# A change to a kernel

A Trainium2 kernel in raw Bass. Each change is traced through the code before it is run; then its result is given, and at the end why.

## The inputs

From the reference program:

~~~python
D_MODEL = 1024
BATCH = 1
SEQ = 256
DEPTH = 2
D_FF = 2816
NORM_EPS = 1e-6
LRU_WIDTH = 512
LRU_HEADS = 8
LRU_HEAD_DIM = LRU_WIDTH // LRU_HEADS
LRU_CONV_WIDTH = 4
LRU_C = 8.0
MLA_HEADS = 8
QK_NOPE_DIM = 64
QK_ROPE_DIM = 32
V_HEAD_DIM = 64
Q_LORA_RANK = 384
KV_LORA_RANK = 256
ROPE_THETA = 10000.0
Q_BLOCK = 128
CONV_CH = 512
CONV_WIDTH = 31
N_BRANCH = 3
IN_A = 2 * LRU_WIDTH
IN_B = Q_LORA_RANK + KV_LORA_RANK + QK_ROPE_DIM
IN_C = 2 * CONV_CH
IN_G = N_BRANCH * D_MODEL
D_IN = IN_A + IN_B + IN_C + IN_G
MAX_POS_OFFSET = 4096
N_HEADS = 16
HEAD_DIM = 64
ATTN_WIDTH = N_HEADS * HEAD_DIM
DILATED_PATTERNS = ((128, 1), (512, 4), (2048, 16))
N_GROUPS = len(DILATED_PATTERNS)
FOX_Q_BLOCK = 128
ROT_DIM = HEAD_DIM // 4
ROPE_THETA_2 = 500000.0
D_FF_2 = -(-8 * D_MODEL // (3 * 256)) * 256
RMS_EPS = 1e-6
NEG_INF = -1e30
N_MIXERS = 2
N_A_LAYERS = (DEPTH + 1) // 2
N_B_LAYERS = DEPTH // 2
_drawn_inputs = setup_inputs
def setup_inputs(seed=0):
    out = dict(first_inputs(seed))
    for name, value in second_inputs(seed + 1).items():
        if name != "x":
            out[name + "_2"] = value
    return out
def setup_inputs(seed=0):
    import zlib
    import numpy as np
    out = dict(_drawn_inputs(seed))
    spreads = {}
    factors = {'ffn1_norm': 3.658,
     'mix_norm': 2.968,
     'lru_b_gate': 8.0,
     'q_norm': 8.0,
     'kv_norm': 8.0,
     'conv_ln_g': 3.847,
     'conv_ln_b': 3.898,
     'ffn2_norm': 4.258,
     'a_norm_2': 6.989,
     'b_norm_2': 6.551,
     'ffn_norm_2': 2.667,
     'final_norm_2': 2.667}
    for name, (base, spread) in spreads.items():
        noise = np.random.default_rng([zlib.crc32(name.encode()), seed]).standard_normal(out[name].shape)
        drawn = base * np.exp(spread * noise) if base else spread * noise
        out[name] = __import__('jax').numpy.asarray(drawn.astype(out[name].dtype))
    for name, factor in factors.items():
        out[name] = (out[name] * factor).astype(out[name].dtype)
    return out
~~~

## The kernel

This version passes the check below. Parts that the changes do not touch are left out, as marked.

~~~python
from contextlib import ExitStack
import numpy as np
import concourse.bass as bass
from concourse import mybir
F32, F32R, BF16, I32 = mybir.dt.float32, mybir.dt.float32r, mybir.dt.bfloat16, mybir.dt.int32
ACT, ALU = mybir.ActivationFunctionType, mybir.AluOpType
AX = mybir.AxisListType.X
P = 128
S, D, DEPTH = 256, 1024, 2
RB = S // P
KT = D // P
FF = 2816
UNITS = FF // 256
W = 512
SLOT = 2048
LRU, CONV, TAPS, LTAPS = 512, 512, 31, 4
QR, KVR, NOPE, ROPE, VD, MH = 384, 256, 64, 32, 64, 8
QK = NOPE + ROPE
HD, NH, GROUPS, ROT = 64, 16, 3, 16
CONV_DVE = 3
EPS = 1e-6
# ... lines 22 to 28 stand in the diff
             + [x for n in range(4) for x in ((f"q{n}", "act"), (f"k{n}", "act"))] + [(f"m{n}", "split") for n in range(4)])
PAIRS = NH // 2
CHUNKS_OF_PAIR = [(t, g) for t in "qkv" for g in range(GROUPS)]
DIL_COLS = [(pair_, t, g) for pair_ in range(PAIRS) for t, g in CHUNKS_OF_PAIR]
# ... lines 33 to 96 left out
        self.ffn_scale, self.layer = ffn_scale, layer
        self.first, self.final = first, final
        self.next, self.early = None, False
        self.by_residue = self.loads_final_gain = False
        self.slot, self.unit, self.udve, self.uact = at["slot"], at["unit"], at["udve"], at["uact"]
        self.turn, self.thi, self.tdve, self.tact = at["turn"], at["thi"], at["tdve"], at["tact"]
        self.x, self.norm, self.gain, self.ffn, self.mix, self.head = (at[k] for k in ("x", "norm", "gain", "ffn", "mix", "head"))
        self.ring, self.third = at["slot"] % 3, at["slot"] // 3
# ... lines 105 to 112 left out
    for (before, b), (p, after) in zip(phases, phases[1:]):
        after.by_residue = p == "dil"
# ... lines 115 to 123 left out
NVEC = sum(c for _, c in VEC.values())
# ... lines 125 to 129 left out
CHUNKS = [("pb0", W), ("pb1", QR + KVR + ROPE - W), ("g00", W), ("g01", W), ("g20", W), ("g21", W), ("cb0", W), ("cb1", W),
          ("g10", W), ("g11", W)]
CHUNK_NAMES = [name for name, _ in CHUNKS]
ROW_CHUNKS = 8
G_BUFFER = (0, 1, 0, 1, 2, 3)
# ... lines 135 to 141 stand in the diff
            return ctx.enter_context(nc.sbuf_tensor(name, shape, dt))
        def sem(name):
            return ctx.enter_context(nc.semaphore(name))
# ... lines 145 to 151 stand in the diff
        bias = sb("bias", [P, 3, W])
        con = sb("con", [P, NCON])
        identb = sb("identb", [P, P], BF16)
        maskb = sb("maskb", [P, 2 * P + RB * W], BF16)
# ... lines 156 to 161 stand in the diff
        psum = ctx.enter_context(nc.psum_tensor("psum", [P, 8, W], F32))
        def con_(n):
            return con[:, CON[n][0]:CON[n][0] + CON[n][1]]
        def vec_(n, i=0, m=1):
            return vec[:, VEC[n][0] + i:VEC[n][0] + i + m]
        ident = con_("ident")
        at = [0]
        def sm(n):
            at[0] += n
            return small[:, at[0] - n:at[0]]
        ss, rs, rs8, ss4, rs4 = sm(2), sm(2), sm(2), sm(4), sm(4)
# ... lines 173 to 179 stand in the diff
        def region(start, *shape):
            n = int(np.prod(shape))
            a = arena[:, start:start + n]
            if len(shape) == 2:
                a = a.rearrange("p (a b) -> p a b", b=shape[1])
            if len(shape) == 3:
                a = a.rearrange("p (a b c) -> p a b c", b=shape[1], c=shape[2])
            return a
# ... lines 188 to 190 left out
        o_mla = o_conv + 4 * (S + TAPS - 1) + 4 * S + 2 * S
# ... lines 192 to 199 left out
        csq = region(o_conv, 4, S)
        crs = region(o_conv + 1144 + 1024, 2, S)
        ctap = region(o_conv + 1144 + 1024, 2, S)
        qT, kT = region(o_mla, MH, S), region(o_mla + 2048, MH, S)
        v_row = region(o_mla + 4096, RB, LRU)
        pm = [[region(o_mla + 5120 + 384 * b + 128 * rb, (rb + 1) * P) for rb in range(RB)] for b in range(2)]
        ptm = [region(at_, 3 * P) for at_ in (o_mla + 5888, o_mla + 6272)]
# ... lines 207 to 213 stand in the diff
        d_v = [region(6656 + 768 * n, RB, GROUPS * P) for n in range(3)]
        d_p = [region(8960 + W * n, W) for n in range(2)]
        d_pt = [region(9984 + W * n, W) for n in range(2)]
        d_rot = [region(13056 + 128 * n, P) for n in range(4)]
        d_x = region(16384, RB, D)
        x_q, x_k = region(0, RB, NH, HD + 2), region(2112, RB, NH, HD + 2)
        x_v = region(4224, RB, D)
        x_qT, x_kT = region(6272, NH, S), region(10368, NH, S)
        x_p = [[region(14464 + 384 * b + 128 * rb, (rb + 1) * P) for rb in range(RB)] for b in range(2)]
        x_pt = [region(at_, 3 * P) for at_ in (15232, 17856)]
        x_o = region(15616, RB, D)
        x_lf = region(17664, 6, RB * NH)
        x_fT = x_pt[1][0:NH, 0:S]
        rscr = [region(o_junk + 256 * n, RB, MH, 16) for n in range(4)]
        loaded = [sem(f"loaded{r}") for r in range(3)]
# ... lines 229 to 235 stand in the diff
        bias_used = sem("bias_used")
        pos_in, con_in, rest_in = sem("positions_in"), sem("first_constants_in"), sem("other_constants_in")
        ones_made = sem("ones_made")
        x_loaded = [sem(f"x_in{c}") for c in range(2)]
        piece_in, piece_hi, piece_lo = [sem(f"first_piece_in{n}") for n in range(4)], sem("first_piece_hi"), sem("first_piece_lo")
        out_act, out_dve = sem("out_quarter_act"), sem("out_quarter_dve")
        masks_done, trig_act, trig_pool = sem("masks_done"), sem("trig_act"), sem("trig_pool")
        s_in, max_done, exp_done, p_turned = sem("scores_in_psum"), sem("max_done"), sem("exp_done"), sem("p_turned")
        pt_act, pt_dve = sem("pt_out_act"), sem("pt_out_dve")
        pv_done, o_done, item_out = sem("pv_done"), sem("o_row_done"), sem("dil_out_lo")
        p_normed, out_hi = sem("p_normed"), sem("dil_out_hi")
        first_ss = sem("squares_but_the_last")
        rs_turned, rs_moved = sem("rs_by_residue_in_psum"), sem("rs_by_residue")
        gain_made, xg_done = sem("combined_gain"), sem("x_times_final_gain")
        lat_row, lat_ss, lat_r = sem("latent_row"), sem("latent_ss"), sem("latent_r")
        lam_dve, lam_act = sem("lambda_dve"), sem("lambda_act")
        pads, xpad_in, xa_done, gates_in, gates_out = sem("pads"), sem("xpad_in"), sem("xa_done"), sem("gates_in_psum"), sem("gates_out")
        tanh_done, sqrt_done, ya_f, ya_hi, ya_lo = (sem(n) for n in ("tanh_done", "sqrt_done", "ya_row", "ya_hi", "ya_lo"))
        sig_out, conv_done, mean_in, cent_done, sq_done, var_in, vare_done, rstd_done, cnorm_done, csilu_done, yc_hi, yc_lo = (
            sem(n) for n in ("glu_sig", "conv_done", "mean_in_psum", "centred", "sq_done", "var_in_psum", "var_eps",
                             "rstd_done", "conv_normed", "conv_silu", "yc_hi", "yc_lo"))
        rope_q, rope_k, conv_pool = sem("rope_q"), sem("rope_k"), sem("conv_pool")
        ix_done, scan_done = sem("i_times_x"), sem("scan_done")
        g_row_in, g_sig = sem("gate_row"), sem("gate_sig")
        merged_done, bias_scaled, bias_merged = sem("merged_done"), sem("conv_bias_scaled"), sem("conv_bias_merged")
        uk_in = sem("uk_in_psum")
        mla_s, mla_max, mla_exp, mla_rden, mla_normed = (sem(n) for n in ("mla_scores", "mla_max", "mla_exp", "mla_rden", "mla_normed"))
        mla_turned, mla_pt, mla_pv, mla_hi, mla_lo = (sem(n) for n in ("mla_p_turned", "mla_pt_out", "mla_pv", "mla_out_hi", "mla_out_lo"))
        rot_done, fox_act, fox_dve, fox_pe, fox_ones = sem("rot_done"), sem("fox_act"), sem("fox_dve"), sem("fox_c_in_psum"), sem("fox_ones")
        f_copied, f_by_row = sem("f_copied"), sem("f_by_row")
        stored, pool_waits = sem("stored"), sem("pool_waits")
# ... lines 267 to 269 left out
        pair = lambda u: psum[:, 2 * (u % 2):2 * (u % 2) + 2]
# ... lines 271 to 274 left out
        def ring(b, i):
            return (b.ring + i) % 3
        def third(b, i):
            return b.third + (b.ring + i) // 3
        def product_in(eng, b, units, name):
# ... lines 280 to 289 stand in the diff
        def fox_f(rb):
            return psum[:, 5, rb * NH:(rb + 1) * NH]
        def mla_scores(h, rb):
            return psum[:, 6 + h % 2, rb * P:rb * P + (rb + 1) * P]
        def conv_acc(t):
            return psum[:, 4 + t // 2, (t % 2) * S:(t % 2 + 1) * S]
# ... lines 296 to 342 left out
        def _(sp):
            def x_half(c):
                sp.dma_start(x[:, :, c * W:(c + 1) * W], x_in.rearrange("(r p) c -> p r c", p=P)[:, :, c * W:(c + 1) * W]).then_inc(x_loaded[c], 16)
            def first_piece(n):
                sp.dma_start(raw[:, 0, n * W:(n + 1) * W], w_stream[0, :, n * W:(n + 1) * W]).then_inc(piece_in[n], 16)
            sp.dma_start(con[:, 0:FIRST], consts[:, 0:FIRST]).then_inc(con_in, 16)
# ... lines 349 to 353 left out
            for s in range(1, 3):
                sp.dma_start(raw[:, s], w_stream[s]).then_inc(loaded[s], 16)
            sp.dma_start(con[:, FIRST:], consts[:, FIRST:]).then_inc(rest_in, 16)
            sp.dma_start(bf_bc, b_f.partition_broadcast(P)).then_inc(rest_in, 16)
            sp.dma_start(gain_f[:], gains[sum("gain" in COUNTS[p] for p, _ in phases)]).then_inc(rest_in, 16)
            def load(b, i, more=0):
                sp.wait_ge(lo_done, b.slot + more + (i + 1))
                src = w_stream[bass.ds(b.slot + more + (i + 3), 1)].rearrange("a p n -> (a p) n")
                sp.dma_start(raw[:, ring(b, i)], src).then_inc(loaded[ring(b, i)], 16)
            def next_gain(b):
# ... lines 364 to 371 stand in the diff
                if b.first:
                    sp.wait_ge(x_done, b.x + 4)
                    sp.dma_start(vec[:], vecs[bass.ds(b.layer, 1)].rearrange("a p n -> (a p) n")).then_inc(vec_in, 16)
                    sp.dma_start(arena[:, o_mla + 5120:o_mla + 6144],
                                 gate_w[bass.ds(b.layer, 1)].rearrange("a p n -> (a p) n")).then_inc(gw_in, 16)
                if b.loads_final_gain:
                    sp.wait_ge(x_done, b.x + 4)
                    sp.dma_start(gfin, fins[1 if b.final else 0].partition_broadcast(P)).then_inc(fin_in, 16)
# ... lines 380 to 383 left out
            def mix(b):
                chunk_at = (0, 1, 2, 13, 14, 18, 22, 25, 27, 28)
                for i in range(COUNTS["mix"]["slot"]):
                    for c in range(len(CHUNKS)):
                        if chunk_at[c] == i:
                            if c >= 3:
                                if CHUNK_NAMES[c - 3] == "cb0":
                                    sp.wait_ge(bias_scaled, b.mix * 2 + 1)
                                else:
                                    sp.wait_ge(bias_used, b.mix * ROW_CHUNKS + (c - 2))
                            cols = CHUNKS[c][1]
                            src = chunks[bass.ds(b.mix * len(CHUNKS) + c, 1), 0:cols].rearrange("a n -> (a n)")
                            sp.dma_start(bias[:, c % 3, 0:cols], src.partition_broadcast(P)).then_inc(bias_in[c % 3], 16)
# ... lines 397 to 407 left out
            for rb in range(RB):
                sp.wait_ge(out_dve, rb + 1)
                sp.dma_start(out[rb * P:(rb + 1) * P, W:], x[:, rb, W:]).then_inc(stored, 16)
            sp.wait_ge(stored, 16 * 2 * RB)
        @block.scalar
        def _(act):
            def split(b, i, more=0, thirds=0):
                r = ring(b, i + 2)
                act.wait_ge(loaded[r], (third(b, i + 2) + thirds - (ring(b, i + 2) == 0)) * 16 + 16)
                if not (i == 0 and isinstance(more, int)):
                    act.wait_ge(slot_used, b.slot + more + i)
                act.activation(whi[:, r], raw[:, r], ACT.Copy).then_inc(hi_done, 1)
            def first_hi(n):
                act.wait_ge(piece_in[n], 16)
                ins = act.activation(whi[:, 0, n * W:(n + 1) * W], raw[:, 0, n * W:(n + 1) * W], ACT.Copy)
                if n == 3:
                    ins.then_inc(hi_done, 1)
                else:
                    ins.then_inc(piece_hi, 1)
            def norm_hi(b, half):
# ... lines 428 to 431 left out
                for n in (2 * half, 2 * half + 1):
                    act.wait_ge(turned, b.turn + n + 1)
                    for i in range(2):
                        ins = act.activation(in_order(b, xTh[:, 2 * n + i]), by_token(b, tbank(n)[:, i * S:(i + 1) * S]), ACT.Copy,
                                             scale=gain[:, 2 * n + i:2 * n + i + 1])
                    ins.then_inc(thi, 1)
            def squares(b):
                act.wait_ge(x_done, b.x + 4)
# ... lines 440 to 449 left out
            def hi_turns(b, plan, name, dst, gains_=None, at_=None):
                act.wait_ge(turned, b.turn + plan.place(name) + 1)
                src = tbank(plan.place(name)) if at_ is None else bank(at_)
                tiles = dst.shape[1]
                if gains_ is None:
                    act.activation(dst, src[:, 0:tiles * S].rearrange("p (t s) -> p t s", s=S), ACT.Copy).then_inc(thi, 1)
                else:
                    for i in range(tiles):
                        ins = act.activation(dst[:, i], src[:, i * S:(i + 1) * S], ACT.Copy, scale=gains_[i])
                    ins.then_inc(thi, 1)
            def attention(b, heads, h0, groups, p_rows, p_cols, tail=lambda h: None):
                lag = buffers(groups)
                def turned_out(h):
# ... lines 463 to 465 left out
                    if groups == 1:
                        act.activation(p_cols[h % 2], psum[:, 6 + h % 2, 0:3 * P], ACT.Copy).then_inc(pt_act, 1)
                    else:
                        act.activation(p_cols[h % 2][:, 0:groups * P], turned_p(groups, h, 0), ACT.Copy).then_inc(pt_act, 1)
# ... lines 470 to 483 left out
            def ffn(b):
                if not b.early:
# ... lines 486 to 488 left out
                        first_hi(n)
                    act.wait_ge(loaded[1], 16)
                    act.activation(whi[:, 1], raw[:, 1], ACT.Copy).then_inc(hi_done, 1)
                norm_hi(b, 1)
# ... lines 493 to 515 stand in the diff
                    act.activation(msin[:], ang[:, 0].rearrange("p (r n) -> p r n", r=RB), ACT.Sin)
                    act.activation(mcos[:], ang[:, 1].rearrange("p (r n) -> p r n", r=RB), ACT.Sin).then_inc(trig_act, 1)
# ... lines 518 to 526 stand in the diff
                next_norm(b)
                if not b.final:
                    split(b, 3 * UNITS - 1)
            def next_norm(b):
                if b.next:
                    norm_hi(b.next, 0)
            def mix(b):
# ... lines 534 to 545 left out
                act.activation(lt[:, 4:8], lt[:, 0:4], ACT.Exp, scale=-1.0).then_inc(lam_act, 1)
                act.wait_ge(r_done, b.norm + 1)
                def rows(name, dst, scale):
# ... lines 549 to 559 left out
                def tiles(names, dst, func, bias_name, b0, extra=None):
                    for n, name in enumerate(names):
                        act.wait_ge(turned, b.turn + plan.place(name) + 1)
# ... lines 563 to 715 left out
            def dil(b):
# ... lines 717 to 724 left out
                def rows(u):
# ... lines 726 to 760 left out
                for k in range(2 * NDIL):
                    u, half = divmod(k, 2)
# ... lines 763 to 868 left out
        def _(dve):
            TS, TT, STT = dve.tensor_scalar, dve.tensor_tensor, dve.scalar_tensor_tensor
# ... lines 871 to 882 left out
            def norm_lo(b, half):
                for n in (2 * half, 2 * half + 1):
# ... lines 885 to 889 left out
                    ins.then_inc(tdve, 1)
            def lo_turns(b, plan, name, lo, hi, gains_=None, at_=None):
                dve.wait_ge(thi, b.thi + plan.upto(name, "split"))
                src = tbank(plan.place(name)) if at_ is None else bank(at_)
                tiles = lo.shape[1]
                if gains_ is None:
                    TT(lo, src[:, 0:tiles * S].rearrange("p (t s) -> p t s", s=S), hi.bitcast(F32), ALU.subtract).then_inc(tdve, 1)
                else:
                    for i in range(tiles):
                        ins = STT(lo[:, i], src[:, i * S:(i + 1) * S], gains_[i], hi[:, i].bitcast(F32), ALU.mult, ALU.subtract)
                    ins.then_inc(tdve, 1)
            def copy_turn(b, plan, name, dst, parts):
                dve.wait_ge(turned, b.turn + (plan.place(name) + 1))
                dve.tensor_copy(dst, tbank(plan.place(name))[0:parts].rearrange("p (t s) -> p t s", s=S)).then_inc(tdve, 1)
            def log1p(out_, e, z, y, p, plus):
# ... lines 905 to 914 left out
                for k in (13, 11, 9, 7, 5, 3):
                    dve.drain()
                    STT(p, p, 1.0 / k, y, ALU.add, ALU.mult)
                dve.drain()
                STT(p, p, 1.0, z, ALU.add, ALU.mult)
                dve.drain()
                return STT(out_, p, 2.0 * sign, term, ALU.mult, ALU.add)
            def residual(u0, scale, ready, quarters):
# ... lines 923 to 929 stand in the diff
                    cols = slice(c * W, (c + 1) * W)
                    TT(d_x[:, rb, cols], x[:, rb, cols], gfin[:, cols], ALU.mult).then_inc(xg_done, 1)
            def next_norm(b):
                if b.next:
                    norm_lo(b.next, 0)
            def attention(b, heads, h0, groups, p_cols, o_rows, more=lambda h: None):
# ... lines 936 to 943 left out
                def o_out(h):
# ... lines 945 to 949 left out
                    for rb in range(RB):
                        scale = rden[:, rb * NH + h - 7:rb * NH + h + 1].unsqueeze(2).to_broadcast([P, 8, 64])
# ... lines 952 to 970 left out
            def ffn(b):
                if not b.early:
# ... lines 973 to 975 left out
                    dve.sem_inc(x_done, 2)
                    for n in range(1, 4):
                        first_lo(n)
                    dve.wait_ge(hi_done, 2)
                    TT(wlo[:, 1], raw[:, 1], whi[:, 1].bitcast(F32), ALU.subtract).then_inc(lo_done, 1)
# ... lines 981 to 1005 stand in the diff
                h_lo(UNITS - 1)
                if not b.final:
                    split(b, 3 * UNITS - 2)
                def ready(c, rb):
                    if c == 1 and rb == 1:
                        dve.wait_ge(slot_used, b.slot + 3 * UNITS)
                    else:
                        dve.wait_ge(ffn_out, b.ffn * 3 + (2 * c + rb + 1 if b.next else 2 * rb + c + 1))
                def last_rows(c, rb):
                    dve.drain()
                    cols = slice(c * W, (c + 1) * W)
# ... lines 1017 to 1035 stand in the diff
                    split(b, 3 * UNITS - 1)
            def mix(b):
                plan, units, M = Order(MIX_TURNS), Order(MIX_UNITS), b.mix
                done = [0]
# ... lines 1040 to 1256 left out
                ready = lambda c, rb: dve.wait_ge(slot_used, b.slot + 35 + c)
# ... lines 1258 to 1261 left out
            def dil(b):
# ... lines 1263 to 1313 left out
                for k in range(2, 2 * NDIL):
                    u, half = divmod(k, 2)
# ... lines 1316 to 1347 left out
                def ready(c, rb):
                    dve.wait_ge(slot_used, b.slot + k + 3 + c)
# ... lines 1350 to 1359 left out
            def fox(b):
# ... lines 1361 to 1380 left out
                for idx, (t, dst) in enumerate((("q", x_qT), ("q", x_qT), ("k", x_kT), ("k", x_kT))):
                    half = idx % 2
# ... lines 1383 to 1393 left out
                def more(h):
# ... lines 1395 to 1403 left out
                def ready(c, rb):
                    dve.wait_ge(slot_used, b.slot + last + c)
# ... lines 1406 to 1410 left out
            def fin(b):
                for rb in range(RB):
                    dve.wait_ge(r_done, b.norm + rb + 1)
                    dve.drain()
                    TS(x[:, rb, W:], d_x[:, rb, W:], rs[:, rb:rb + 1], None, ALU.mult).then_inc(out_dve, 1)
# ... lines 1416 to 1418 left out
            dve.sem_inc(x_done, 2)
            run_phases(dve, lambda p, b: {"ffn": ffn, "mix": mix, "dil": dil, "fox": fox, "fin": fin}[p](b))
        @block.gpsimd
        def _(pool):
            TS, TT = pool.tensor_scalar, pool.tensor_tensor
            def wait(what, count):
                pool.wait_ge(what, count)
                pool.sem_inc(pool_waits, 1)
            def rms(b):
                wait(ss_done, b.norm * 2 + 2)
                TS(rs, ss, 1.0 / D, EPS, ALU.mult, ALU.add)
# ... lines 1430 to 1435 stand in the diff
                TT(ss_f[:, 0:2], ss8[:, 0:2], ss8[:, 4:6], ALU.add)
                pool.drain()
                TS(rs_f, ss_f[:, 0:2], 1.0 / D, EPS, ALU.mult, ALU.add)
                pool.drain()
                TS(ss_f[:, 2:4], rs_f, EPS * D, None, ALU.mult)
# ... lines 1441 to 1444 left out
                wait(ss_done, b.norm * 2 + 2)
# ... lines 1446 to 1449 left out
                TT(rs, rs, mhalf[:, 0:2], ALU.pow).then_inc(r_done, 1)
# ... lines 1451 to 1458 left out
            def mix(b):
                plan, units, M = Order(MIX_TURNS), Order(MIX_UNITS), b.mix
                wait(trig_act, 1)
                wait(x_done, b.x + 4)
# ... lines 1463 to 1520 left out
            def dil(b):
# ... lines 1522 to 1525 left out
                for u in range(NDIL):
# ... lines 1527 to 1529 left out
                    rows = d_stage[:, u % 2, :, c0:c1].rearrange("p r (h d) -> p r h d", d=HD)
# ... lines 1531 to 1578 left out
            def ffn(b):
# ... lines 1580 to 1593 left out
        def _(pe):
            def use(b, i, kts, cols, hi, lo, ready, dst, start, stop, more=0, order=None, done=None):
                r = ring(b, i)
                first = isinstance(i, int) and isinstance(more, int) and b.slot + more + i == 0
                if not first:
                    pe.wait_ge(lo_done, b.slot + more + (i + 1))
                for n, (kt, at_) in enumerate(kts):
                    if first and n < 3:
                        pe.wait_ge(piece_lo, n + 1)
                    elif first:
                        pe.wait_ge(lo_done, 1)
                    ready(kt)
                    for rb in range(RB):
                        rows = slice(rb * P, (rb + 1) * P)
                        for k, (s, w) in enumerate(((hi, whi), (hi, wlo), (lo, whi))):
                            ins = pe.matmul(dst(rb), s(kt)[:, rows], w[:, r, at_:at_ + cols],
                                            start=start and n == 0 and k == 0, stop=stop and n == len(kts) - 1 and k == 2)
                return ins
            def norm_turn(b, n):
                pe.wait_ge(x_done, b.x + (2 if n < 2 else 4))
                if n >= 2 or b.early:
                    pe.wait_ge(tdve, b.tdve + (n - 1))
# ... lines 1616 to 1619 left out
                ins.then_inc(turned, 1)
# ... lines 1621 to 1623 left out
            def x_ready(b):
                def ready(kt):
                    if kt == 2:
                        norm_turn(b, 2)
                        norm_turn(b, 3)
                    if kt % 2 == 0:
                        pe.wait_ge(tdve, b.tdve + (kt // 2 + 1))
                return ready
            xh, xl = (lambda kt: xTh[:, kt]), (lambda kt: xTl[:, kt])
            never = lambda kt: None
            def busy(n):
                for _ in range(n):
                    pe.matmul(psum[:, 5, 0:P], ones[:], ones[:], start=True, stop=True)
            def ffn(b):
# ... lines 1638 to 1649 stand in the diff
                    for t in range(2):
                        for k, (s, w) in enumerate(((hh, whi), (hh, wlo), (hl, whi))):
                            ins = pe.matmul(pair(c)[:, rb], s[:, t, rows], w[:, r, t * D + c * W:t * D + (c + 1) * W],
                                            start=start and t == 0 and k == 0, stop=stop and t == 1 and k == 2)
                    return ins
                def down(i, j, more=0, first=False):
                    for c in range(2):
# ... lines 1657 to 1689 stand in the diff
                        down_block(before, j - 1, 1, 1).then_inc(slot_used, 1)
                        down_block(last, j, 0, 1, stop=True).then_inc(ffn_out, 1)
                        down_block(last, j, 1, 1, stop=True).then_inc(slot_used, 1)
# ... lines 1693 to 1700 stand in the diff
                    down_block(before, j - 1, 1, 1).then_inc(slot_used, 1)
# ... lines 1702 to 1709 stand in the diff
                last_units()
            def turn(b, plan, name, parts, at_=None):
                t = plan.place(name)
                dst = tbank(t) if at_ is None else bank(at_)
                if t >= 2:
# ... lines 1715 to 1717 left out
                    else:
                        pe.wait_ge(tdve, b.tdve + plan.upto(before, "split", "dve"))
                for col, rows in parts:
                    ins = pe.transpose(dst[0:rows.shape[1], col:col + P], rows, ident)
                ins.then_inc(turned, 1)
            def turns_left(b, plan, name):
                pe.wait_ge(tact, b.tact + plan.upto(name, "act"))
                pe.wait_ge(tdve, b.tdve + plan.upto(name, "split", "dve"))
# ... lines 1726 to 1745 left out
            def attention(b, heads, h0, groups, p_rows, p_cols, q_of, k_of, masks, v_of, before_pv=lambda: None):
# ... lines 1747 to 1768 left out
                def copied(h, rb):
                    if groups > 1 and rb == 1:
                        pe.wait_ge(pt_dve, h + 1)
                    else:
                        pe.wait_ge(pt_act, b.head + (h + 1))
# ... lines 1774 to 1811 left out
            def mix(b):
# ... lines 1813 to 1816 left out
                def with_hooks(hooks, first=never):
                    def ready(kt):
                        first(kt)
                        for go in hooks.get(kt, ()):
                            go()
# ... lines 1822 to 1968 left out
            def dil(b):
# ... lines 1970 to 1973 left out
                def residue_scales():
                    pe.wait_ge(r_done, b.norm + 1)
                    for blk in range(RB):
                        for c in range(2):
                            for rb in range(RB):
                                rows = slice(64 * c + 32 * rb, 64 * c + 32 * rb + 32)
                                ins = pe.matmul(psum[rows, 4, blk:blk + 1], ident[:, 2 * blk + c::4], rs[:, rb:rb + 1], start=True, stop=True)
                    ins.then_inc(rs_turned, 1)
                def scores_of(first):
# ... lines 1983 to 1995 left out
                    rows = [slice(0, HD), slice(HD, 2 * HD)]
# ... lines 1997 to 2009 left out
                def pv(first):
# ... lines 2011 to 2015 left out
                    for n, (g, kb) in enumerate(((0, 0), (0, 1), (1, blk), (2, blk))):
                        for half in range(2):
                            rows = slice(HD * half, HD * half + HD)
# ... lines 2019 to 2090 left out
            def fox(b):
# ... lines 2092 to 2122 left out
                def sums():
                    pe.wait_ge(fox_dve, 2)
                    lf = x_lf[:, 3].rearrange("p (r h) -> p r h", r=RB)
                    pe.matmul(psum[:, 4, 0:NH], con_("upper"), lf[:, 0], start=True, stop=True)
                    pe.matmul(psum[:, 4, NH:2 * NH], con_("upper"), lf[:, 1], start=True, stop=False)
                    pe.matmul(psum[:, 4, NH:2 * NH], ones[:], lf[:, 0], start=False, stop=True).then_inc(fox_pe, 1)
# ... lines 2129 to 2159 left out
                def out(c, k):
                    u = units.place(f"wo{c}")
                    def ready(kt):
                        if kt % 2 == 0:
                            pe.wait_ge(tdve, b.tdve + plan.upto(f"o{kt // 2}", "split", "dve"))
                        if c == 1 and kt == 6:
                            norm_turns(b.next)
# ... lines 2167 to 2185 left out
def weight_slots(a):
# ... lines 2187 to 2190 left out
    def ffn(w1, w2):
        def up(j):
            gu = np.concatenate([w1[:, 256 * j:256 * (j + 1)], w1[:, FF + 256 * j:FF + 256 * (j + 1)]], axis=1)
            yield from unit(gu, 0, W)
# ... lines 2195 to 2244 left out
    first, second = unit(w, 0, W)
# ... lines 2246 to 2255 left out
def shape_constants():
# ... lines 2257 to 2266 left out
    for blk in range(RB):
        q, own = t[blk * P:(blk + 1) * P, None], t[None, blk * P:(blk + 1) * P]
        near = (t[None] <= q) & (q - t[None] <= P)
        seen = [near] + [(own <= q) & ((q - own) % dil == 0) for dil in (4, 16)]
# ... lines 2271 to 2274 left out
    rows = lambda t: t.reshape(RB, P, ROT // 2).transpose(1, 0, 2).reshape(P, -1)
# ... lines 2276 to 2278 left out
def kernel(**inputs):
# ... lines 2280 to 2290 left out
    gains = np.stack([columns(v) for v in norms])
    vecs = np.zeros((DEPTH, P, NVEC), np.float32)
    gate_w = np.zeros((DEPTH, P, 4, 2, P), np.float32)
    chunks = np.zeros((DEPTH, len(CHUNKS), W), np.float32)
# ... lines 2295 to 2317 left out
        chunks[l, 0] = b_in[pb0:pb0 + W]
# ... lines 2319 to 2323 left out
    arrays = {
        "w_stream": stream, "gains": gains, "vecs": vecs, "gate_w": gate_w.reshape(DEPTH, P, -1),
        "chunks": chunks.reshape(-1, W), "b_f": a["b_f_2"][0], "fins": np.stack([a["final_norm"], a["final_norm_2"]]),
        "consts": shape_constants(), "x_in": a["x"][0], "positions": columns(a["positions"][0]),
    }
    arrays = {k: np.ascontiguousarray(v) for k, v in arrays.items()}
# ... lines 2330 to 2335 stand in the diff
~~~

## The check

Each version is built for the chip and then run in the instruction-level simulator with its race detector on. The run must end, and the outputs must be finite and agree with the reference within bounds. A version can fail by a data race, a semaphore race, a deadlock, NaN or inf, wrong values, a read of memory that it has not written, or a refusal by the build. The simulator fills memory that was never written with NaN and refuses most reads of bytes that still belong to an earlier tile.

## Change 1, to the kernel above

~~~diff
--- before.py
+++ after.py
@@ -22,7 +22,7 @@
 NEG = -1e30
 TWO_PI = 2.0 * np.pi
 NORM_TURNS = [(f"norm{b}", "split") for b in range(4)]
-FFN_TURNS = NORM_TURNS + [(f"h{j}.{rb}", "split") for j in range(UNITS) for rb in range(RB)]
+FFN_TURNS = NORM_TURNS
 MIX_TURNS = (NORM_TURNS + [("glu0", "act"), ("glu1", "act"), ("val0", "dve"), ("val1", "dve"), ("lx0", "act"), ("lx1", "act"),
                            ("gelu0", "act"), ("gelu1", "act")]
              + [(f"lat{n}", "split") for n in range(4)]
@@ -135,7 +135,7 @@
 G_ORDER = (0, 1, 4, 5, 2, 3)
 G_PLACE = tuple(G_ORDER.index(n) for n in range(6))
 MPAIRS = MH // 2
-def program(nc, w_stream, gains, vecs, gate_w, chunks, b_f, fins, consts, x_in, positions, out):
+def program(nc, w_stream, gains, vecs, gate_w, chunks, b_f, fins, consts, x_in, positions, out, rs_dram):
     ctx = ExitStack()
     with ctx:
         def sb(name, shape, dt=F32):
@@ -145,7 +145,8 @@
         raw = sb("raw", [P, 3, SLOT])
         whi = sb("whi", [P, 3, SLOT], F32R)
         wlo = sb("wlo", [P, 3, SLOT], F32R)
-        xTh, xTl = sb("xTh", [P, KT, S], F32R), sb("xTl", [P, KT, S], F32R)
+        xT = sb("xT", [P, KT, 2, S], F32R)
+        xTh, xTl = xT[:, :, 0], xT[:, :, 1]
         latT = sb("latT", [P, 2, 5, S], F32R)
         braT = sb("braT", [P, 2, 4, S], F32R)
         x = sb("x", [P, RB, D])
@@ -156,6 +157,7 @@
         ones = sb("ones", [P, P])
         mean_w = sb("mean_w", [P, P])
         vec = sb("vec", [P, NVEC])
+        rs_row = sb("rs_row", [P, S])
         gain, gain_f = sb("gain", [P, KT]), sb("gain_f", [P, KT])
         small = sb("small", [P, 256])
         arena = sb("arena", [P, 22600])
@@ -173,7 +175,7 @@
         mhalf, lsc, lexp, lt = sm(8), sm(4), sm(4), sm(20)
         negmax, den, rden = sm(32), sm(32), sm(32)
         posf, bf_bc = sm(2), sm(NH)
-        rs_res, rs_f, ss8, ss_f = sm(2), sm(2), sm(8), sm(4)
+        rs_res, rs_f, ss8, ss_f, rs_out = sm(2), sm(2), sm(8), sm(4), sm(2)
         posi = sb("posi", [P, RB], I32)
         mcos, msin = sb("mcos", [P, RB, ROPE // 2]), sb("msin", [P, RB, ROPE // 2])
         ang = sb("ang", [P, 4, RB * ROPE // 2])
@@ -207,7 +209,7 @@
         gw = region(o_mla + 5120, 4, 2, P)
         o_junk = o_mla + 6272
         junk = arena[:, o_junk:o_junk + D]
-        f_sg, f_h = region(o_mla, RB, 256), region(o_mla + 512, RB, 256)
+        f_lo, f_g, f_u = region(o_mla, 4, S), region(o_mla + 1024, 2, S), region(o_mla + 1536, 2, S)
         gfin = arena[:, o_g:o_g + D]
         d_stage = region(0, 2, RB, W)
         d_T = [region(2048 + 1536 * n, 6, S) for n in range(3)]
@@ -229,7 +231,9 @@
         hi_done, lo_done, slot_used = sem("hi_done"), sem("lo_done"), sem("slot_used")
         turned, thi, tdve, tact = sem("turned"), sem("turn_hi"), sem("turn_dve"), sem("turn_act")
         x_done, ss_done, r_done = sem("x_done"), sem("ss_done"), sem("r_done")
-        silu_done, h_row, ffn_out = sem("silu_done"), sem("h_row_done"), sem("ffn_out_in_psum")
+        gate_in, low_copied, gate_scaled, up_out = sem("gate_in_psum"), sem("low_halves_copied"), sem("gate_times_rs"), sem("up_out_of_psum")
+        silu_done, h_done, h_hi_done, h_lo_done = sem("silu_done"), sem("h_done"), sem("h_hi_done"), sem("h_lo_done")
+        ffn_out, rs_stored, rs_row_in = sem("ffn_out_in_psum"), sem("rs_stored"), sem("rs_row_in")
         udve, uact = sem("unit_out_dve"), sem("unit_out_act")
         gain_in, vec_in, gw_in, fin_in = sem("gain_in"), sem("vec_in"), sem("gate_w_in"), sem("final_gain_in")
         bias_in = [sem(f"bias_in{r}") for r in range(3)]
@@ -280,10 +284,11 @@
             eng.wait_ge(slot_used, b.slot + units.slots_upto(name))
         def unit_products(eng, b, j):
             eng.wait_ge(slot_used, b.slot + (2 if isinstance(j, int) and j == 0 else j * 3 + 1))
-        def gate_up(b, j):
-            if isinstance(j, int) and j == 0:
-                return pair(0)
-            return psum[:, 4:6]
+        def up_bank(j):
+            return 0 if isinstance(j, int) and j == 0 else 4
+        def up_half(j, part, low):
+            first = up_bank(j) + 2 * part
+            return psum[:, first:first + 2, low * S:(low + 1) * S]
         def h_of(b, j, part):
             t0 = 2 if isinstance(j, int) and j == UNITS - 1 else 0
             return braT[:, part, t0:t0 + 2]
@@ -364,8 +369,15 @@
                 sp.wait_ge(tdve, b.tdve + 4)
                 src = gains[bass.ds(b.gain + 1, 1)].rearrange("a p n -> (a p) n")
                 sp.dma_start(gain[:], src).then_inc(gain_in, 16)
+            def rs_by_column(b):
+                sp.wait_ge(r_done, b.norm + 1)
+                sp.dma_start(rs_dram.rearrange("(p r) -> p r", r=RB), rs).then_inc(rs_stored, 16)
+                sp.wait_ge(rs_stored, b.ffn * 16 + 16)
+                sp.dma_start(rs_row[:], rs_dram.partition_broadcast(P)).then_inc(rs_row_in, 16)
             def ffn(b):
                 for i in range(8):
+                    if i == 3:
+                        rs_by_column(b)
                     load(b, i)
                 if not b.final:
                     next_gain(b)
@@ -493,23 +505,29 @@
                 squares(b)
                 split(b, 0)
                 split(b, 1)
+                def copied(j):
+                    n = b.ffn * UNITS + j
+                    act.wait_ge(gate_in, n + 1)
+                    if not (isinstance(j, int) and j == 0):
+                        act.wait_ge(up_out, n)
+                    act.activation(f_lo[:, 0:2], up_half(j, 0, 1), ACT.Copy).then_inc(low_copied, 1)
+                    unit_products(act, b, j)
+                    act.activation(f_lo[:, 2:4], up_half(j, 1, 1), ACT.Copy).then_inc(low_copied, 1)
                 def silu(j):
-                    unit_products(act, b, j)
-                    for rb in range(RB):
-                        act.activation(f_sg[:, rb], gate_up(b, j)[:, rb, 0:256], ACT.Silu, scale=rs[:, rb:rb + 1]).then_inc(silu_done, 1)
+                    act.wait_ge(gate_scaled, b.ffn * UNITS + j + 1)
+                    act.activation(f_g, f_g, ACT.Silu).then_inc(silu_done, 1)
                 def h_hi(j):
-                    for rb in range(RB):
-                        act.wait_ge(turned, b.turn + j * 2 + (5 + rb))
-                        act.activation(h_of(b, j, 0)[:, :, rb * P:(rb + 1) * P], psum[:, 6 + rb, 0:256].rearrange("p (t s) -> p t s", s=P),
-                                       ACT.Copy).then_inc(thi, 1)
+                    act.wait_ge(h_done, b.ffn * UNITS + j + 1)
+                    act.activation(h_of(b, j, 0), f_u, ACT.Copy).then_inc(h_hi_done, 1)
                 def unit(j, ahead=3):
                     split(b, -1, more=j * 3, thirds=j)
                     h_hi(j - 1)
                     split(b, 0, more=j * 3, thirds=j)
+                    copied(j)
                     silu(j)
                     if ahead == 3:
                         split(b, 1, more=j * 3, thirds=j)
-                act.wait_ge(r_done, b.norm + 1)
+                copied(0)
                 silu(0)
                 if not b.early:
                     act.wait_ge(trig_pool, 1)
@@ -518,9 +536,9 @@
                 with act.Fori(1, UNITS - 1) as j:
                     unit(j)
                 unit(UNITS - 1, ahead=2)
+                h_hi(UNITS - 1)
                 if not b.final:
                     split(b, 3 * UNITS - 2)
-                h_hi(UNITS - 1)
                 if b.next and b.next.by_residue:
                     act.wait_ge(x_done, b.next.x + 2)
                     half_squares(0, 0)
@@ -923,7 +941,8 @@
                 for c, rb in quarters:
                     ready(c, rb)
                     xs = x[:, rb, c * W:(c + 1) * W]
-                    STT(xs, pair(u0 + c)[:, rb], scale, xs, ALU.mult, ALU.add).then_inc(x_done, 1)
+                    by = scale if isinstance(scale, float) else scale[:, rb:rb + 1]
+                    STT(xs, pair(u0 + c)[:, rb], by, xs, ALU.mult, ALU.add).then_inc(x_done, 1)
             def times_final_gain(c):
                 dve.drain()
                 for rb in range(RB):
@@ -981,25 +1000,35 @@
                 norm_lo(b, 1)
                 split(b, 0)
                 split(b, 1)
-                def h_rows(j):
-                    for rb in range(RB):
-                        dve.wait_ge(silu_done, b.ffn * (2 * UNITS) + j * 2 + (rb + 1))
-                        ins = STT(f_h[:, rb], gate_up(b, j)[:, rb, 256:512], rs[:, rb:rb + 1], f_sg[:, rb], ALU.mult, ALU.mult)
-                    ins.then_inc(h_row, 1)
+                def sums(j):
+                    n = b.ffn * UNITS + j
+                    if isinstance(j, int) and j == 0:
+                        dve.wait_ge(rs_row_in, b.ffn * 16 + 16)
+                    dve.wait_ge(low_copied, 2 * n + 1)
+                    TT(f_g, up_half(j, 0, 0), f_lo[:, 0:2], ALU.add)
+                    dve.drain()
+                    by_row = f_g.rearrange("p t (r c) -> p t r c", r=RB)
+                    by = rs_row[:].rearrange("p (c r) -> p r c", r=RB).unsqueeze(1).to_broadcast([P, 2, RB, P])
+                    TT(by_row, by_row, by, ALU.mult).then_inc(gate_scaled, 1)
+                    dve.wait_ge(low_copied, 2 * n + 2)
+                    TT(f_u, up_half(j, 1, 0), f_lo[:, 2:4], ALU.add).then_inc(up_out, 1)
+                def h(j):
+                    dve.drain()
+                    dve.wait_ge(silu_done, b.ffn * UNITS + j + 1)
+                    TT(f_u, f_u, f_g, ALU.mult).then_inc(h_done, 1)
                 def h_lo(j):
-                    for rb in range(RB):
-                        dve.wait_ge(thi, b.thi + j * 2 + (5 + rb))
-                        rows = slice(rb * P, (rb + 1) * P)
-                        TT(h_of(b, j, 1)[:, :, rows], psum[:, 6 + rb, 0:256].rearrange("p (t s) -> p t s", s=P),
-                           h_of(b, j, 0)[:, :, rows].bitcast(F32), ALU.subtract).then_inc(tdve, 1)
+                    dve.wait_ge(h_hi_done, b.ffn * UNITS + j + 1)
+                    TT(h_of(b, j, 1), f_u, h_of(b, j, 0).bitcast(F32), ALU.subtract).then_inc(h_lo_done, 1)
                 def unit(j, ahead=3):
                     split(b, -1, more=j * 3)
                     h_lo(j - 1)
                     split(b, 0, more=j * 3)
-                    h_rows(j)
+                    sums(j)
+                    h(j)
                     if ahead == 3:
                         split(b, 1, more=j * 3)
-                h_rows(0)
+                sums(0)
+                h(0)
                 with dve.Fori(1, UNITS - 1) as j:
                     unit(j)
                 unit(UNITS - 1, ahead=2)
@@ -1017,19 +1046,19 @@
                     TT(d_x[:, rb, cols], x[:, rb, cols], gfin[:, cols], ALU.mult).then_inc(xg_done, 1)
                 if not b.next:
                     dve.wait_ge(fin_in, 32)
-                    residual(0, b.ffn_scale, ready, ((0, 0), (1, 0)))
+                    residual(0, rs_out, ready, ((0, 0), (1, 0)))
                     last_rows(0, 0)
                     last_rows(1, 0)
                     for c in range(2):
-                        residual(0, b.ffn_scale, ready, ((c, 1),))
+                        residual(0, rs_out, ready, ((c, 1),))
                         last_rows(c, 1)
                     return
-                residual(0, b.ffn_scale, ready, ((0, 0), (0, 1)))
+                residual(0, rs_out, ready, ((0, 0), (0, 1)))
                 if b.next and b.next.by_residue:
                     dve.wait_ge(fin_in, 16)
                     times_final_gain(0)
                 next_norm(b)
-                residual(0, b.ffn_scale, ready, ((1, 0), (1, 1)))
+                residual(0, rs_out, ready, ((1, 0), (1, 1)))
                 if b.next and b.next.by_residue:
                     times_final_gain(1)
                 if not b.final:
@@ -1430,6 +1459,7 @@
                 pool.drain()
                 TT(rs, rs, mhalf[:, 0:2], ALU.pow)
                 pool.drain()
+                TS(rs_out, rs, b.ffn_scale, None, ALU.mult)
                 TS(rs8, rs, HD ** -0.5, None, ALU.mult).then_inc(r_done, 1)
             def double_rms(b):
                 wait(first_ss, 2)
@@ -1638,12 +1668,41 @@
                 if not b.early:
                     norm_turns(b)
                     busy(5)
-                def up(i, half, ready=never, more=0, j=1):
-                    ins = use(b, i, [(4 * half + k, k * W) for k in range(4)], W, xh, xl, ready, lambda rb: gate_up(b, j)[:, rb],
-                              half == 0, half == 1, more=more)
+                def up(i, half, j, ready=never, more=0):
+                    r, start = ring(b, i), isinstance(j, int) and j == 0
+                    first = start and half == 0 and not b.early
+                    if not (start or half or (isinstance(j, int) and j == 1)):
+                        pe.wait_ge(up_out, b.ffn * UNITS + j)
+                    if not first:
+                        pe.wait_ge(lo_done, b.slot + more + (i + 1))
+                    if half and not start:
+                        order = [(k, m) for m in range(4) for k in range(4)]
+                    elif start and half == 0 and b.early:
+                        order = [(k, m) for ms in ((0, 1), (2, 3)) for k in range(2) for m in ms] + [(k, m) for k in (2, 3) for m in range(4)]
+                    else:
+                        order = [(k, m) for k in range(4) for m in range(4)]
+                    seen = set()
+                    for k, m in order:
+                        kt = 4 * half + k
+                        if k not in seen:
+                            seen.add(k)
+                            if first and k < 3:
+                                pe.wait_ge(piece_lo, k + 1)
+                            elif first:
+                                pe.wait_ge(lo_done, 1)
+                            ready(kt)
+                        dst, at_ = psum[:, up_bank(j) + m], k * W + m * P
+                        both, high = xT[:, kt].rearrange("p a s -> p (a s)"), xT[:, kt, 0]
+                        if kt == 0:
+                            pe.matmul(dst, whi[:, r, at_:at_ + P], both, start=True, stop=False)
+                        pe.matmul(dst[:, 0:S], wlo[:, r, at_:at_ + P], high, start=False, stop=False)
+                        if kt:
+                            ins = pe.matmul(dst, whi[:, r, at_:at_ + P], both, start=False, stop=kt == KT - 1)
+                            if kt == KT - 1 and m == 1:
+                                ins.then_inc(gate_in, 1)
                     ins.then_inc(slot_used, 1)
                 def down_block(i, j, c, rb, more=0, start=False, stop=False):
-                    pe.wait_ge(tdve, b.tdve + j * 2 + 6)
+                    pe.wait_ge(h_lo_done, b.ffn * UNITS + j + 1)
                     pe.wait_ge(lo_done, b.slot + more + (i + 1))
                     r, rows = ring(b, i), slice(rb * P, (rb + 1) * P)
                     hh, hl = h_of(b, j, 0), h_of(b, j, 1)
@@ -1657,33 +1716,18 @@
                         for rb in range(RB):
                             ins = down_block(i, j, c, rb, more, first)
                     ins.then_inc(slot_used, 1)
-                def turn_h(j):
-                    for rb in range(RB):
-                        pe.wait_ge(tdve, b.tdve + j * 2 + (3 + rb))
-                        for t in range(2):
-                            ins = pe.transpose(psum[:, 6 + rb, t * P:(t + 1) * P], f_h[:, rb, t * P:(t + 1) * P], ident)
-                        ins.then_inc(turned, 1)
                 def unit(j, first=False):
-                    if not first:
-                        pe.wait_ge(h_row, b.ffn * UNITS + j)
-                    up(-1, 0, more=j * 3)
-                    if first:
-                        pe.wait_ge(h_row, b.ffn * UNITS + j)
-                    turn_h(j - 1)
-                    up(0, 1, more=j * 3)
+                    up(-1, 0, j, more=j * 3)
+                    up(0, 1, j, more=j * 3)
                     down(1, j - 1, more=j * 3, first=first)
                 def last_units():
                     j = UNITS - 1
-                    pe.wait_ge(h_row, b.ffn * UNITS + j)
-                    up(3 * j - 1, 0)
-                    turn_h(j - 1)
-                    up(3 * j, 1)
+                    up(3 * j - 1, 0, j)
+                    up(3 * j, 1, j)
                     before, last = 3 * j + 1, 3 * j + 2
                     if not b.next:
                         down_block(before, j - 1, 0, 0)
                         down_block(before, j - 1, 1, 0)
-                        pe.wait_ge(h_row, b.ffn * UNITS + UNITS)
-                        turn_h(j)
                         down_block(before, j - 1, 0, 1)
                         down_block(last, j, 0, 0, stop=True).then_inc(ffn_out, 1)
                         down_block(last, j, 1, 0, stop=True).then_inc(ffn_out, 1)
@@ -1693,8 +1737,6 @@
                         return
                     down_block(before, j - 1, 0, 0)
                     down_block(before, j - 1, 0, 1)
-                    pe.wait_ge(h_row, b.ffn * UNITS + UNITS)
-                    turn_h(j)
                     down_block(before, j - 1, 1, 0)
                     down_block(last, j, 0, 0, stop=True).then_inc(ffn_out, 1)
                     down_block(last, j, 0, 1, stop=True).then_inc(ffn_out, 1)
@@ -1702,8 +1744,8 @@
                     norm_turns(b.next)
                     down_block(last, j, 1, 0, stop=True).then_inc(ffn_out, 1)
                     down_block(last, j, 1, 1, stop=True).then_inc(slot_used, 1)
-                up(0, 0, ready=x_ready(b), j=0)
-                up(1, 1, ready=x_ready(b), j=0)
+                up(0, 0, 0, ready=x_ready(b))
+                up(1, 1, 0, ready=x_ready(b))
                 unit(1, first=True)
                 with pe.Fori(2, UNITS - 1) as j:
                     unit(j)
@@ -2330,6 +2372,7 @@
     nc = bacc.Bacc("TRN2", target_bir_lowering=False, num_devices=1, dynamic_dma_scratch_size=1024)
     args = [nc.dram_tensor(k, v.shape, mybir.dt.from_np(v.dtype), kind="ExternalInput").ap() for k, v in arrays.items()]
     args.append(nc.dram_tensor("out", (S, D), F32, kind="ExternalOutput").ap())
+    args.append(nc.dram_tensor("rs_dram", (S,), F32).ap())
     program(nc, *args)
     r = run_bass_kernel_spmd(nc, [arrays], core_ids=[0])
     return r.results[0]["out"].reshape(1, S, D)
~~~

### Trace

1. The hunks, in the diff's order.
- `FFN_TURNS` loses the `h{j}.{rb}` turns, so `turned`, `thi` and `tdve` advance by 4 per ffn.
- `program` gains `rs_dram`. `xTh`/`xTl` become strided views of `xT [P, KT, 2, S]`. `rs_row [P, S]` and `rs_out` (2 columns of `small`) are new.
- `f_sg`, `f_h` become `f_lo` (4×S), `f_g` and `f_u` (2×S each) at `o_mla`..`o_mla+2048`.
- Semaphores: `h_row` goes; `gate_in`, `low_copied`, `gate_scaled`, `up_out`, `h_done`, `h_hi_done`, `h_lo_done`, `rs_stored`, `rs_row_in` arrive.
- `gate_up` becomes `up_bank`/`up_half`: banks 0-3 for j = 0, 4-7 otherwise.
- SP: `rs_by_column` before load 3. ACT: `copied`, `silu`, `h_hi`. DVE: `sums`, `h`, `h_lo`, and a residual scaled by `rs_out`. Pool: `TS(rs_out...)`. PE: transposed `up`, with `turn_h` removed.

2. Shapes of the new product. `dst` is `psum[:, bank]`, 512 columns; the stationary operand is `whi[:, r, at_:at_+P]`, 128×128; the moving operand is `both`, 512 columns (high 256, low 256). The `a` and `s` dims of `xT` are adjacent, so the flattening is legal. Columns 0:S receive hi·hi plus wlo·high; columns S:2S receive whi·low. `sums` adds the halves. Units are F rows: m = 0,1 gate, m = 2,3 up, which matches the packing `gu` = 256 gate columns, then 256 up, with `k*W + m*P`. The output is h transposed, [256 units in 2 tiles, S tokens], the layout of `h_of` (2 tiles of S). The arithmetic agrees.

3. Start flags. For kt = 0 the first matmul covers the whole bank with `start=True`, then wlo accumulates on 0:S. For kt > 0 wlo precedes whi, and the last instruction carries `stop=kt == KT-1`. Each bank has one group, so the zero-region rule in the Trainium skill's PSUM page is kept. Could another group be open in a bank at once? For j ≥ 1, banks 4-7 hold the units and 0-3 the down sums (`pair(0)`, `pair(1)`). For j = 0, banks 0-3 are used before the first down.

4. Does unit 1's down overwrite unit 0's results in banks 0-3 too early? `down_block` waits `h_lo_done ≥ b.ffn*11 + (j-1) + 1`, which is `b.ffn*11 + 1` for j-1 = 0. `h_lo(0)` follows `h_hi(0)`, which follows `h_done`, which follows both reads in `sums(0)` and ACT's `copied(0)`. All reads of banks 0-3 are complete. Closed.

5. Can unit j's up overwrite banks 4-7 before unit j-1 was read? For j ≥ 2, `up(half=0)` waits `up_out ≥ b.ffn*11 + j`. After `sums(j-1)` the count is `b.ffn*11 + j`. `up_out` follows `low_copied` at 2n+2, and DVE's earlier gate read precedes it in queue order with a drain and a gated wait. Closed. For j = 1 banks 4-7 need no wait on unit 0, but norm turns and `busy(5)` on bank 5 were there. `busy` is PE and in order. The `tbank` lines are left out; `up(0,0,0)` at kt = 6 waits `tdve` for all four norm turns through `x_ready`, and `norm_lo` reads the turn after `norm_hi`. Closed if tbank lies in 4-7.

6. Does `tbank` fall in 0-3 for an early-norm ffn or in `norm_turns(b.next)`? The old `pair(0)` was banks 0 and 1 for j = 0, with the down sums in 0-3; now j = 0 also takes banks 2 and 3. Before the ffn, banks 2 and 3 hold the previous phase's output column c = 1 when its pair is `pair(1)`. The early order begins with `ms in ((0, 1), (2, 3))` for k in 0,1, so m = 2,3 follow `ready(0)` and `ready(1)` only. For `b.early`, kt = 0 waits `tdve ≥ b.tdve+1`. Does that order banks 2,3 behind the c = 1 residual? The order list is m 0,1 for k = 0,1, then m 2,3 for k = 0,1, then k = 2,3. `x_ready` calls `norm_turn(2)`, `norm_turn(3)` at kt = 2, and those wait `x_done ≥ b.x+4`. But `ready(2)` comes after the (2,3) block at k = 0,1, so banks 2,3 may be written first.

7. What is in banks 2,3 at that time? The preceding phase ends with `residual` reading `pair(u0 + c)`. DVE's order there: residual c = 0, `next_norm` (norm_lo half 0, giving tdve +2), then residual c = 1. So with kt 0 and 1 needing only `tdve+1`, PE could write m = 2,3 while DVE still reads `pair(u0+1)`. Which pair that is depends on `u0`: c = 0 uses `pair(u0)` and c = 1 uses `pair(u0+1)`. If u0 is odd, c = 1 lies in banks 0,1; if even, in banks 2,3.

8. The old code wrote `pair(0)` at kt = 0 behind the same waits, so banks 0,1 were then not the c = 1 banks for an early ffn, or another wait covered them. The `u0` values for mix, dil and fox are on left-out lines. An even `u0` puts c = 1 in banks 2,3, and the new order `(0,1),(2,3)` delays m = 2,3 only behind four pairs of matmuls.

9. Is there any wait in between? `use` formerly waited on `lo_done` for slot i; the new `up` waits `lo_done ≥ b.slot + 1` once. Lo-half splits on DVE for slot 0 of an early ffn come where? In `ffn` DVE: `norm_lo(b,1)`, `split(b,0)`, `split(b,1)`; these split slot i+2. Slots 0 and 1 are split at the end of the previous phase: in the ffn text, `split(b, 3*UNITS-1)` sits after the c = 1 residual, and splits slot +2, which is slot 1 of the next phase. `split(3*UNITS-2)`, slot 0 of the next, precedes the residual. The ffn therefore gets `lo_done ≥ b.slot+1` before c = 1 is done, if the other phases follow the same pattern. No printed line puts the read first.

10. Correction on the c = 1 side: `ready = lambda c, rb: dve.wait_ge(slot_used, b.slot + 35 + c)` shows the mix phase's c = 1 product ends on its last slot, and PE finishes it before the ffn. PE's hook `if c == 1 and kt == 6: norm_turns(b.next)` in fox shows the next norm's turns issue inside the c = 1 product, so ACT and DVE may complete norm half 0 before c = 1 ends. DVE then reads c = 1 (2 × 512 columns) right when PE starts `up(0,0,0)`. PE's m = 0,1 at k = 0,1 are about eight matmuls of 256 to 512 columns. The early branch exists precisely to order m = 0,1 ahead, leaving m = 2,3 unguarded except by `ready(1)`, an empty wait since kt % 2 = 1. The race depends on `u0`, unprinted for mix, dil and fox; the split placement of `m` suggests c = 1 lies in banks 2,3.

11. SP and rs. `rs_by_column` waits `r_done ≥ b.norm+1`, stores `rs` in (p r) order and waits `rs_stored`. The broadcast fills `rs_row[c*2+r]`; `p (c r) -> p r c` puts r*128 + c first, matching token r*128+c. `rs_stored ≥ b.ffn*16+16` agrees with one store per ffn. Reuse of `rs_row` is ordered by the next `r_done`, behind x_done of later phases. `rs` is [128,2], stored contiguously, 8 bytes per partition.

12. Deadlock check: SP holds load 3 until `r_done`, which needs squares on ACT, after `norm_hi(b,1)`. Slots 0-2 were already loaded, and `squares` comes before `split(b,0)`, needing slot 2. Nothing in that chain needs slot 3. PE unit 0 needs slots 0,1. Closed.

13. ACT `copied(0)` before `silu(0)`; `unit_products` for j = 0 waits slot_used b.slot+2. `f_lo[:, 0:2]` for j waits `up_out ≥ n`, so DVE has read the prior `f_lo`. `f_u` rewritten by `sums(j)` follows `h_lo(j-1)` on DVE, which waited `h_hi_done`; `f_g` likewise follows. In `h_lo` then `sums`, same-engine writes follow reads: the `f_u` write behind the drain in `sums`, the `f_g` write behind `h_lo`'s wait on `h_hi_done`. `h` drains before reading `f_u`; `h_lo(j-1)` reads `f_u` written in `h` with h_hi_done after `h_done`. Closed. ACT rewrites `h_of` hi for j while PE reads j-1: `h_hi(j-1)` comes after `split(-1)`, whose `slot_used ≥ b.slot + 3j - 1` covers the down of j-2 at slot 3j-2. The last unit uses tiles 2:4. Closed.

14. Bank conflicts in PSUM: `gate_in` fires after kt 7, m = 1 while PE goes on to banks m = 2,3; ACT reads the low columns of gate banks and DVE the high columns of the same banks. DVE waits `low_copied ≥ 2n+1`, so ACT is out first. Up banks follow `slot_used` and 2n+2. For j = 0 the order is (k, m), k = 3 m = 1 then m = 2,3, also clean. `copied(0)` in bank 0 closed.

15. `rs_out` is written before `rs8` on Pool with `r_done` on the latter, same partitions and cores; DVE reaches it far behind `rs_row_in`. `isinstance(scale, float)` holds for the other phases if they pass 1.0. `small` takes 182 of its 256 columns.

16. Weighing. Waits on units, h, rs and banks 4-7 close. The one open place is banks 2,3 in an early ffn, where the guard rests on `u0`, unprinted for mix, dil and fox, and on norm order. The special order for `b.early` looks written for that hazard: it defers m = 2,3 only within k < 2, so it is aimed at timing or at norm turns 2,3, which sit at k = 2. The printed lines do not prove the race. The forecast leans to a pass, the riskiest access being PE's first write to banks 2,3, with a race as the named alternative.

Verdict before the run: it passes the check (chance of passing: 57 in 100).

### Result

The version failed with a data race.

~~~text
RaceCondition: Single-core race (core 0)
WRITE(whi) without proper synchronization with prior op READ(whi) which is PE instruction #889, but this WRITE is only synchronized with PE instructions through #888.
Prior Instruction I-5859 :  PE Matmult wait:S[lo_done]>=30 out=[dt.float32@psum_set+2048:[[4096, 128], [1, 512]]] in=[dt.float32r@xT_set:[[4096, 128], [1, 512]], dt.float32r@whi_set+4096:[[6144, 128], [1, 128]]] start_tensor_calc=True stop_tensor_calc=False tile_size=(128, 128) tile_position=(0, 0) 
Current Instruction I-832 : ACT Activation wait:S[loaded2]>=176 out=[dt.float32r@whi_set+4096:[[6144, 128], [1, 2048]]] in=[dt.float32@raw_set+4096:[[6144, 128], [1, 2048]], 0, 1, 0] func=ActivationFunctionType.Copy  update:S[hi_done]++1
~~~

## Trying a fix

PE #889 reads `whi` ring 2 for bank 4 at `lo_done` >= 30: slot 29, `up(3 * j - 1, 0, j)` at j = 10. The ACT write behind `loaded2` >= 176 puts slot 32 there: `split(b, 0, more=j * 3)` in `unit(UNITS - 1, ahead=2)`. With i 0 and `more` the integer 30, `split` skips its `slot_used` wait. Formerly `h_hi(9)` waited on `turn_h(9)`, issued after that product; the new `h_done` wait does not imply it. Restoring the wait at `split` supplies 30 uses; only `more == 0` should skip. A related ordering is missing in the early ffn: unit 0 now also writes banks 2 and 3, likely still read by the previous c = 1 residual, before `x_done` reaches `b.x + 4`. A wait there closes it.

~~~diff
--- before.py
+++ after.py
@@ -427,5 +427,5 @@
                 r = ring(b, i + 2)
                 act.wait_ge(loaded[r], (third(b, i + 2) + thirds - (ring(b, i + 2) == 0)) * 16 + 16)
-                if not (i == 0 and isinstance(more, int)):
+                if not (i == 0 and isinstance(more, int) and more == 0):
                     act.wait_ge(slot_used, b.slot + more + i)
                 act.activation(whi[:, r], raw[:, r], ACT.Copy).then_inc(hi_done, 1)
@@ -1692,4 +1692,6 @@
                                 pe.wait_ge(lo_done, 1)
                             ready(kt)
+                        if start and kt == 0 and m == 2 and b.early:
+                            pe.wait_ge(x_done, b.x + 4)
                         dst, at_ = psum[:, up_bank(j) + m], k * W + m * P
                         both, high = xT[:, kt].rearrange("p a s -> p (a s)"), xT[:, kt, 0]
~~~

Slot 32 now waits until slot 29's product has raised `slot_used` to 30. That product needs only `up_out` 10 and the earlier split of slot 29, so no cycle arises. The `x_done` wait precedes the same wait in `norm_turn(b, 2)`, and the matmuls in between signal nobody, so it cannot add a deadlock. The remaining risk is a later fault the first one hid, in arena reuse or another left-out line; the printed orderings favour a pass. Chance of passing: 77 in 100.

The patched version passed the check.

The run confirms the ACT wait; it does not test the `x_done` wait alone, and the patched version was not run on a chip. The patch cures the reported fault. "Restoring the wait" is inexact: this line never emitted it for more = 30. "Needs only" leaves out PE's queue order: the down product of slot 28 comes first and waits for `h_lo_done` 9, which ACT and DVE raise before that split, so there is still no cycle. The second hunk rests on left-out lines, as "likely" admits, and gives up overlap of unit 0's first products into banks 2 and 3 with the previous residual.

## Why change 1 failed

A buffer may be refilled only behind its last reader; here `slot_used` at 30 counts that reader, the product of slot 29. Before the change, the `turned` wait in `h_hi` supplied that order in place of the skipped one. The Trainium skill's architecture page calls unsynchronised access to the same memory by parallel engines a real hazard. A chip could therefore load overwritten weights (not run).

The trace in hindsight. No step visited `split(b, 0, more=j*3, thirds=j)`. Step 13 took the wait of `split(-1)`, correctly 3j - 1, but only to protect `h_of`; whether the next split had a wait of its own was not asked. Step 12 followed slot loads at the start only, and took load 3 for slot 3, while `load(b, 3)` fills slot 6; its conclusion of no deadlock stands. The removal of `turn_h` was never paired with ACT's removed wait on `turned`. Step 5 puts the wait at kt = 6 in `up(0,0,0)`; that call covers kt 0 to 3, and the wait belongs to `up(1, 1, 0)`.

Steps 6 to 10 found a second weak place: banks 2 and 3 in an early ffn. Step 16 then waved it away as "aimed at timing or at norm turns". Its claim that this was "the one open place" is false: the reuse of the `whi` buffers was open too. The patched version guards those banks as well. That they race in the failing version is likely but not run, since the check stopped earlier.

To carry over. When a change removes a handshake between two engines, list every buffer reuse that relied on it, and evaluate conditional waits such as `isinstance(more, int)` for the peeled last iteration as well as for the loop.
